# A change to a kernel

A Trainium2 kernel in Tile for eight cores. Each change is traced through the code before it is run; then its result is given, and at the end why.

## The inputs

From the reference program:

~~~python
D_MODEL = 1024
BATCH = 1
SEQ = 1024
DEPTH = 1
N_BRANCH = 4
MIX = D_MODEL // 4
ML_HEADS = 4
ML_DH = MIX // ML_HEADS
ML_CHUNK = 64
GLA_HEADS = 4
GLA_DH = MIX // GLA_HEADS
GLA_RANK = 16
GLA_TAU = 16.0
GLA_CHUNK = 16
CONF_WIDTH = 31
SC_WIDTH = 3
FFN_WIDTH = 3
FFN_HIDDEN = ((8 * D_MODEL // 3 + 255) // 256) * 256
EPS = 1e-6
IN_SPLITS = (
    ("ml_q", MIX), ("ml_k", MIX), ("ml_v", MIX), ("ml_o", MIX),
    ("ml_i", ML_HEADS), ("ml_f", ML_HEADS),
    ("gla_q", MIX), ("gla_k", MIX), ("gla_v", MIX), ("gla_r", MIX), ("gla_a", GLA_RANK),
    ("conf", 2 * MIX),
    ("sc", 3 * MIX),
    ("gate", N_BRANCH * D_MODEL),
)
IN_WIDTH = sum(w for _, w in IN_SPLITS)
kernel_name = "hybrid_gated_mlstm_gla_conformer_shortconv_block"
_drawn_inputs = setup_float32
def setup_float32(seed: int = 0) -> dict:
    key = jax.random.key(0)
    keys = list(jax.random.split(key, 40))
    def nrm(shape, scale):
        return jax.random.normal(keys.pop(), shape, jnp.float32) * scale
    L = DEPTH
    D = D_MODEL
    return {
        "x": nrm((BATCH, SEQ, D), 1.0),
        "c": nrm((BATCH, D), 1.0),
        "ada_w": nrm((L, D, 6 * D), 0.5 * D ** -0.5),
        "ada_b": nrm((L, 6 * D), 0.02),
        "tm_pre_g": 1.0 + nrm((L, D), 0.05),
        "tm_post_g": 1.0 + nrm((L, D), 0.05),
        "cm_pre_g": 1.0 + nrm((L, D), 0.05),
        "cm_post_g": 1.0 + nrm((L, D), 0.05),
        "w_in": nrm((L, D, IN_WIDTH), D ** -0.5),
        "ml_i_bias": nrm((L, ML_HEADS), 0.1),
        "ml_f_bias": 3.0 + nrm((L, ML_HEADS), 0.5),
        "ml_norm_g": 1.0 + nrm((L, MIX), 0.05),
        "w_ml_out": nrm((L, MIX, D), MIX ** -0.5),
        "gla_w_a2": nrm((L, GLA_RANK, MIX), GLA_RANK ** -0.5),
        "gla_a_bias": nrm((L, MIX), 0.1),
        "gla_norm_g": 1.0 + nrm((L, MIX), 0.05),
        "w_gla_out": nrm((L, MIX, D), MIX ** -0.5),
        "conf_dw_w": nrm((L, CONF_WIDTH, MIX), CONF_WIDTH ** -0.5),
        "conf_dw_b": nrm((L, MIX), 0.02),
        "conf_ln_g": 1.0 + nrm((L, MIX), 0.05),
        "conf_ln_b": nrm((L, MIX), 0.02),
        "w_conf_out": nrm((L, MIX, D), MIX ** -0.5),
        "conf_out_b": nrm((L, D), 0.02),
        "sc_dw_w": nrm((L, SC_WIDTH, MIX), SC_WIDTH ** -0.5),
        "w_sc_out": nrm((L, MIX, D), MIX ** -0.5),
        "merge_gate_b": nrm((L, N_BRANCH * D), 0.02),
        "w_o": nrm((L, D, D), D ** -0.5),
        "ffn_w_up": nrm((L, D, 2 * FFN_HIDDEN), D ** -0.5),
        "ffn_dw_w": nrm((L, FFN_WIDTH, 2 * FFN_HIDDEN), FFN_WIDTH ** -0.5),
        "ffn_w_down": nrm((L, FFN_HIDDEN, D), FFN_HIDDEN ** -0.5),
    }
def setup_float32(seed=0):
    import zlib
    import numpy as np
    out = dict(_drawn_inputs(seed))
    spreads = {}
    factors = {'tm_post_g': 3.828,
     'cm_pre_g': 2.903,
     'cm_post_g': 3.894,
     'ml_i_bias': 64.0,
     'ml_norm_g': 8.0,
     'gla_a_bias': 8.0,
     'gla_norm_g': 8.0,
     'conf_dw_b': 8.0,
     'conf_ln_g': 8.0,
     'conf_ln_b': 40.845,
     'conf_out_b': 29.215,
     'merge_gate_b': 8.0}
    for name, (base, spread) in spreads.items():
        noise = np.random.default_rng([zlib.crc32(name.encode()), seed]).standard_normal(out[name].shape)
        drawn = base * np.exp(spread * noise) if base else spread * noise
        out[name] = __import__('jax').numpy.asarray(drawn.astype(out[name].dtype))
    for name, factor in factors.items():
        out[name] = (out[name] * factor).astype(out[name].dtype)
    return out
def setup_inputs():
    return {k: jnp.asarray(v).astype(jnp.bfloat16) for k, v in setup_float32(0).items()}
~~~

## The kernel

This version passes the check below. Parts that the changes do not touch are left out, as marked.

~~~python
import numpy as np
import ml_dtypes
import concourse.bass as bass
import concourse.tile as tile
from concourse import mybir
from concourse import replica_groups as rgm
from concourse.libnrt import PhysicalAddress
BF = mybir.dt.bfloat16
F = mybir.dt.float32
I16 = mybir.dt.int16
A = mybir.ActivationFunctionType
O = mybir.AluOpType
X = mybir.AxisListType.X
ds = bass.ds
G8 = [list(range(8))]
EPS = 1e-6
NEG = -1e30
HW = 352
def input_shard_spec():
    return {
        "x": (None, ("core_a", "core_b", "hbm"), None),
        "c": (None, ("core_a", "core_b", "hbm")),
        "ada_w": (None, ("core_a", "core_b", "hbm"), None),
    }
def _consts():
    bf = ml_dtypes.bfloat16
    s = np.arange(128)[:, None]
    t = np.arange(128)[None, :]
    cb = np.zeros((128, 3, 128), np.float32)
    cb[:, 0] = np.eye(128)
# ... lines 31 to 45 left out
def kernel(tc, ins, outs):
    nc = tc.nc
    V, S, P, T = nc.vector, nc.scalar, nc.gpsimd, nc.tensor
# ... lines 49 to 54 left out
    with tc.sbuf_pool(name="sb", bufs=1) as sb, tc.psum_pool(name="ps", bufs=1) as ps:
        def psum(shape, dt, tag, bufs, name):
            return ps.tile(shape, dt, tag=tag, bufs=bufs, name=name)
        def mm(shape, name, dt=F):
            return psum(shape, dt, "mm", 4, name)
        def sm(shape, name, dt=F):
            return psum(shape, dt, "sm", 4, name)
        def t_(shape, dt, name, **k):
            return sb.tile(shape, dt, name=name, **k)
        live = []
        cap_now = [3.3]
        def ld(out, in_, cost=0.0, q=None, cap=None):
            cap = cap or cap_now[0]
            d = (q or nc.sync).dma_start(out=out, in_=in_)
            if cost:
                tot = 0.0
                for prev, c_ in reversed(live):
                    tot += c_
                    if tot >= cap:
                        tc.add_manual_dep(d.ins, prev.ins.name,
                                          mybir.DependencyInfo(mybir.DependencyClass.Sync, mybir.DependencyReason.DATA),
                                          reason="bounded DMA backlog")
                        break
                live.append((d, cost))
            return d
        def v128(name):
            return ins[name][0, :].rearrange("(r c) -> r c", c=128)
        c_sb = t_([128, 1], BF, "c_sb")
        ada_d = ins["ada_w"][0, :, :]
        ada_t = t_([128, 2048], BF, "ada_t")
        cb = t_([128, 3, 128], BF, "cb")
        R0 = t_([64, 128], BF, "R0")
        w_in = ins["w_in"][0, :, :].rearrange("(k p) c -> p k c", p=128)
        w1 = [t_([128, 8, 128], BF, f"w1_{j}") for j in range(3)]
        wg = [t_([128, 8, 128], BF, f"wg{b}") for b in range(4)]
        x_own = t_([128, 1024], BF, "x_own")
        ld(c_sb[:], ins["c"][0, :].rearrange("(p o) -> p o", o=1))
        for i in range(2):
            ld(x_own[:, 512 * i:512 * i + 512], ins["x"][0, :, 512 * i:512 * i + 512], 0.4)
        ld(ada_t[:], ada_d[:, 0:2048], 1.6)
        pid = nc.sync.partition_id()
        offs = [pid * 128, pid * 128 + 1032, pid * 128 + 2072 + (pid // 4) * 256]
        wsm = t_([128, 8, 80], BF, "wsm")
        R1 = t_([68, 128], BF, "R1")
        R3 = t_([64, 128], BF, "R3")
        warm_in = t_([128, 512], BF, "warm_in")
        R2 = t_([32, 128], BF, "R2")
        ifb = t_([36, 2], BF, "ifb")
        for z in (wsm, R3, ifb):
            P.memset(z[:], 0.0)
        wa2 = t_([16, 256], BF, "wa2")
        cf = t_([4, 644], F, "cf")
        mk = t_([128, 128], I16, "mk")
        co = t_([128, 32], F, "co")
        cob = t_([128, 1024], BF, "cob")
        ada_r = t_([128, 4096], BF, "ada_r", tag="w_up_s")
        ident, ones, negm = cb[:, 0, :], cb[:, 1, :], cb[:, 2, :]
        ndexp, ones4, d4 = cf[:, 0:512], cf[:, 512:640], cf[:, 640:644]
        oneh, ngm, nj0 = co[:, 0:8], co[:, 8:16], co[:, 16:24]
        def load_w1(j):
            for k in (0, 4):
                ld(w1[j][:, k:k + 4], w_in[:, k:k + 4, ds(offs[j], 128)], 0.75)
        def load_wg(b):
            for k in (0, 4):
                ld(wg[b][:, k:k + 4], w_in[:, k:k + 4, ds(pid * 128 + 3352 + 1024 * b, 128)], 0.75)
        ld(cb[:], cb_d[:, :, :], 0.3)
        ld(R0[0:8, :], v128("tm_pre_g"))
        ld(R0[8:56, :], v128("ada_b"))
        def row(r0, n, src):
            ld(R3[r0:r0 + n, :], src)
        ld(wsm[:, :, 0:8], w_in[:, :, 1024:1032], 0.45)
        ld(wsm[:, :, 64:80], w_in[:, :, 2056:2072], 0.45)
        load_w1(0)
        ld(R1[0:6, :], ins["sc_dw_w"][0, :, :].rearrange("k (r c) -> (k r) c", c=128))
        ld(R1[6:68, :], ins["conf_dw_w"][0, :, :].rearrange("k (r c) -> (k r) c", c=128))
        load_w1(1)
        ld(ifb[0:4, 0:1], ins["ml_i_bias"][0, :].rearrange("(p o) -> p o", o=1))
        ld(ifb[32:36, 1:2], ins["ml_f_bias"][0, :].rearrange("(p o) -> p o", o=1))
        ld(wa2[:], ins["gla_w_a2"][0, :, :])
        row(36, 2, v128("gla_a_bias"))
        row(32, 2, v128("ml_norm_g"))
        row(34, 2, v128("gla_norm_g"))
        row(38, 2, v128("conf_dw_b"))
        row(40, 2, v128("conf_ln_g"))
        row(42, 2, v128("conf_ln_b"))
        row(44, 4, ins["merge_gate_b"][0, :].rearrange("(b d) -> b d", b=4)[:, ds(pid * 128, 128)])
        load_w1(2)
        ld(cf[:], cf_d[:, :])
        ld(co[:], co_d[ds(pid, 1), :].to_broadcast([128, 32]))
        load_wg(3)
        ld(mk[:], mk_d[:, :])
        row(8, 8, v128("tm_post_g"))
        row(16, 8, v128("cm_pre_g"))
        row(24, 8, v128("cm_post_g"))
        load_wg(2)
        on1 = t_([128, 128], F, "on1")
        epsh = t_([128, 8], F, "epsh")
        epsc = t_([128, 1], F, "epsc")
        cbias = t_([128, 2], F, "cbias")
        nz = t_([4, 128], F, "nz")
        qzm = t_([128, 2, 2, 128], BF, "qzm")
        qzg = t_([128, 2, 2, 128], BF, "qzg")
        vaug = t_([128, 4, 65], BF, "vaug")
        ATg = t_([128, 4, 128], BF, "ATg")
        pay = t_([128, 140], F, "pay")
        sA = t_([128, 8, 128], BF, "sA")
        sB = t_([128, 8, 128], BF, "sB")
        sC = t_([128, 8, 160], BF, "sC")
        rA = t_([128, 8, 128], BF, "rA")
        rB = t_([128, 8, 128], BF, "rB")
        rC = t_([128, 8, 160], BF, "rC")
        V.memset(warm_in[:], 0.0)
        V.memset(epsc[:], EPS)
        keep = tc.keep_in_program_order
        keep(S.preload_act_table_set("natural_log_exp_and_others"))
        def a2a(dst, src, pat="R p S f -> S p R f"):
            with tc.collective(replica_groups=G8, shared_outs=[dst], sems=1) as cc:
                inc = cc.remote_dma_broadcast_einops(dst, src, remote_sem=cc.sems[0], rearrange=pat)
                cc.wait_inc(cc.sems[0], inc, acquire=[dst])
        def ag(dst, src):
            with tc.collective(replica_groups=G8, shared_outs=[dst], sems=1) as cc:
                inc = cc.remote_dma_broadcast_einops(dst, src, remote_sem=cc.sems[0], repeat="R p f -> S p R f")
                cc.wait_inc(cc.sems[0], inc, acquire=[dst])
        ET = mybir.EngineType
        with tc.manual_schedule(engines={ET.PE, ET.Activation, ET.DVE, ET.Pool}):
            ce = t_([128, 4], F, "ce")
            S.activation(ce[:, 0:1], c_sb[:], A.Exp, scale=-1.0)
            V.tensor_scalar(out=ce[:, 1:2], in0=ce[:, 0:1], scalar1=1.0, scalar2=None, op0=O.add)
            V.reciprocal(ce[:, 2:3], ce[:, 1:2])
            cs = t_([128, 1], BF, "cs")
            V.tensor_tensor(out=cs[:], in0=ce[:, 2:3], in1=c_sb[:], op=O.mult)
            G1 = t_([128, 8], F, "G1")
            ssq = t_([128, 4], F, "ssq")
            rs = t_([128, 2], F, "rs")
            jk = t_([128, 1024], BF, "jk", tag="gs1")
            xs = t_([128, 1024], BF, "xs", tag="gs0")
            xn = [t_([128, 4, 128], BF, f"xn{i}", tag=f"gs{2 + i}") for i in range(2)]
            hT = t_([128, 4, 8, 2, 128], BF, "hT", tag="bigB0")
            pw = mm([128, 512], "warm")
            for i in range(7):
                T.matmul(pw[:], warm_in[:, 0:128], warm_in[:], start=True, stop=True)
            S.activation(jk[:, 0:512], x_own[:, 0:512], A.Square, accum_out=ssq[:, 0:1])
            V.scalar_tensor_tensor(out=jk[:, 512:1024], in0=x_own[:, 512:1024], scalar=1.0, in1=x_own[:, 512:1024],
                                   op0=O.mult, op1=O.mult, accum_out=ssq[:, 1:2])
            V.tensor_scalar(out=ssq[:, 2:3], in0=ssq[:, 1:2], scalar1=1.0 / 1024, scalar2=EPS, op0=O.mult, op1=O.add)
            S.activation(rs[:, 0:1], ssq[:, 0:1], A.Ln, scale=1.0 / 1024, bias=ssq[:, 2:3])
            S.activation(rs[:, 1:2], rs[:, 0:1], A.Exp, scale=-0.5)
            for i in range(2):
                V.tensor_scalar(out=xs[:, 512 * i:512 * i + 512], in0=x_own[:, 512 * i:512 * i + 512], scalar1=rs[:, 1:2], scalar2=None, op0=O.mult)
            def mod_mm(w, n, name):
                pm = sm([128, 32], "pm" + name)
                for i in range(n):
                    T.matmul(pm[:, i:i + 1], w[:, 128 * i:128 * i + 128], cs[:], start=True, stop=True)
                mine = t_([128, n], F, "mm" + name)
                V.tensor_copy(mine[:], pm[:, 0:n])
                ev = t_([128, 8, n], F, "me" + name)
                res = t_([128, n], F, "mr" + name)
                def fin(bias):
                    V.tensor_reduce(out=res[:], in_=ev[:].rearrange("p r i -> p i r"), axis=X, op=O.add)
                    V.tensor_tensor(out=res[:], in0=res[:], in1=bias, op=O.add)
                return res, ev, mine, fin
            mod_t, ev_t, mine_t, fin_t = mod_mm(ada_t, 16, "t")
            def to_cols(R, n, name):
                v = t_([128, n], F, name)
                pv = sm([128, n], "pv", BF)
                T.transpose(pv[:], R[0:n, :], ident[0:n, 0:n])
                V.tensor_copy(v[:], pv[:])
                return v
            SH1 = mod_t[:, 0:8]
            cw = t_([128, 68], BF, "cw")
            xTo = t_([128, 8, 128], BF, "xTo")
            xsq = t_([128, 8, 128], BF, "xsq", tag="wsq")
            hTo = t_([128, 8, 128], BF, "hTo")
            px = [mm([128, 4, 128], "px", BF) for _ in range(2)]
            for k in range(8):
                T.transpose(px[k // 4][:, k % 4, :], xs[:, 128 * k:128 * k + 128], ident)
            V.tensor_copy(xn[0][:], px[0][:])
            S.activation(xn[1][:], px[1][:], A.Copy)
            dsts = [hT[:, c].rearrange("p s k t -> p s (k t)") for c in range(4)]
            with tc.collective(replica_groups=G8, shared_outs=[ev_t[:]] + dsts, sems=5) as cc:
                incs = [cc.remote_dma_broadcast_einops(ev_t[:], mine_t[:], remote_sem=cc.sems[4], repeat="R p f -> S p R f")]
                for c in range(4):
                    src = xn[c // 2][:, 2 * (c % 2):2 * (c % 2) + 2].rearrange("p k t -> p (k t)")
                    incs.append(cc.remote_dma_broadcast_einops(dsts[c], src, remote_sem=cc.sems[c], repeat="R p f -> S p R f"))
                cc.wait_inc(cc.sems[4], incs[0], acquire=[ev_t[:]])
                for c in range(4):
                    cc.wait_inc(cc.sems[c], incs[c + 1], acquire=[dsts[c]])
            v0 = to_cols(R0, 56, "v0")
            pxo = sm([128, 8, 128], "pxo", BF)
            for k in range(8):
                T.transpose(pxo[:, k, :], x_own[:, 128 * k:128 * k + 128], ident)
            S.activation(xTo[:], pxo[:], A.Copy)
            S.activation(xsq[:], xTo[:], A.Square)
            V.memset(R2[:], 0.0)
            V.memset(cob[:], 0.0)
            V.memset(on1[:], 1.0)
            V.memset(epsh[:], -0.5)
            V.memset(cbias[:, 0:1], EPS)
            V.memset(cbias[:, 1:2], float(np.log(0.5)))
            V.memset(nz[:], 0.0)
            for q in (qzm, qzg):
                V.memset(q[64:128, :, 0, :], 0.0)
                V.memset(q[0:64, :, 1, :], 0.0)
            V.memset(vaug[:, :, 64:65], 1.0)
            V.memset(ATg[:], 0.0)
            V.memset(pay[:, 139:140], 0.0)
            V.memset(sC[:, 0, 0:32], 0.0)
            V.tensor_copy(wsm[:, :, 32:36], wsm[:, :, 4:8])
            pvw = sm([128, 68], "pvw", BF)
            T.transpose(pvw[:], R1[:], ident[0:68, 0:68])
            V.tensor_copy(cw[:, 0:6], pvw[:, 0:6])
            V.tensor_scalar(out=cw[:, 6:68], in0=pvw[:, 6:68], scalar1=0.5, scalar2=None, op0=O.mult)
            pxx = sm([128, 128], "pxx")
            for k in range(8):
                T.matmul(pxx[:], ones, xsq[:, k, :], start=k == 0, stop=k == 7)
            sxx = t_([128, 128], F, "sxx")
            S.activation(sxx[:], pxx[:], A.Copy)
            pw = sm([128, 512], "warm")
            for i in range(4):
                T.matmul(pw[:], ident, warm_in[:], start=True, stop=True)
            fin_t(v0[:, 8:24])
            V.scalar_tensor_tensor(out=G1[:], in0=mod_t[:, 8:16], scalar=1.0, in1=v0[:, 0:8], op0=O.add, op1=O.mult)
            for k in range(8):
                if k < 4:
                    V.tensor_scalar(out=hTo[:, k, :], in0=xn[0][:, k, :], scalar1=G1[:, k:k + 1], scalar2=SH1[:, k:k + 1], op0=O.mult, op1=O.add)
                else:
                    S.activation(hTo[:, k, :], xn[1][:, k - 4, :], A.Identity, scale=G1[:, k:k + 1], bias=SH1[:, k:k + 1])
            def modulate(k):
                o = hT[:, k // 2, :, k % 2, :]
                V.tensor_scalar(out=o, in0=o, scalar1=G1[:, k:k + 1], scalar2=SH1[:, k:k + 1], op0=O.mult, op1=O.add)
            wbg = t_([128, 8, 256], BF, "wbg", tag="ada_t")
            ld(wbg[:], w_in[:, :, 2584:2840], 1.6)
            hv = t_([128, 16], F, "hv")
            dg = t_([128, 68, 128], BF, "dg", tag="bigD")
            def diag(eng, i0):
                eng.tensor_tensor(out=dg[:, i0:i0 + 4, :], in0=ident.unsqueeze(1).to_broadcast([128, 4, 128]),
                                  in1=cw[:, i0:i0 + 4].unsqueeze(2).to_broadcast([128, 4, 128]), op=O.mult)
            for i0 in range(0, 32, 4):
                diag(P, i0)
            cap_now[0] = 1.5
            for q in range(4):
                ld(ada_r[:, 1024 * q:1024 * q + 1024], ada_d[:, 2048 + 1024 * q:3072 + 1024 * q], 0.8)
            load_wg(1)
            load_wg(0)
            ld(cob[0:1, :], ins["conf_out_b"][:, :])
            wouts = []
            xa = [t_([128, 4, 1024], BF, f"w_b{h}", tag=f"bigA{h}") for h in range(2)]
            for i, nm in enumerate(("w_sc_out", "w_conf_out", "w_gla_out", "w_ml_out")):
                w = xa[i // 2][:, 2 * (i % 2):2 * (i % 2) + 2, :]
                for k in range(2):
                    ld(w[:, k], ins[nm][0, 128 * k:128 * k + 128, :], 0.8)
                wouts.append(w)
            w_sc, w_conf, w_gla, w_ml = wouts
            w_o = t_([128, 8, 1024], BF, "w_o_s")
            for k in range(8):
                ld(w_o[:, k], ins["w_o"][0, 128 * k:128 * k + 128, :], 0.8)
                if k < 6:
                    g, j = k // 3, k % 3
                    n = 128 if j < 2 else 96
                    ld(R2[9 * g + 3 * j:9 * g + 3 * j + 3, 0:n], ins["ffn_dw_w"][0, :, :][:, ds(pid * HW + 2816 * g + 128 * j, n)])
            dn_d = ins["ffn_w_down"][0, :, :].rearrange("(s r) d -> r s d", r=HW)
            w_dn = []
            def load_dn(j, tag):
                r0, r1 = ((0, 128), (128, 256), (256, 352))[j]
                w = t_([128, 8, 1024], BF, f"w_dn{j}", tag=tag)
                for s4 in range(8):
                    ld(w[0:r1 - r0, s4], dn_d[r0:r1, s4, :], 0.8)
                w_dn.append(w)
            def proj(w, h, name, k0=0, k1=8, p_=None):
                p_ = p_ or mm([128, 512], name)
                for kt in range(k0, k1):
                    T.matmul(toks(p_), w[:, kt, :], hT[:, kt // 2, 4 * h:4 * h + 4, kt % 2, :], start=kt == 0, stop=kt == 7)
                return p_
            def toks(p_):
                return p_[:].rearrange("p (s t) -> p s t", s=4)
            gs = [t_([128, 8, 128], BF, f"gs{i}") for i in range(4)]
            gr = [t_([128, 8, 128], BF, f"gr{i}") for i in range(4)]
            def gate(b, h):
                return proj(wg[b], h, "p2")
            def gate_fin(b, h, p2):
                S.activation(gs[b][:, 4 * h:4 * h + 4, :], toks(p2), A.Tanh, scale=0.5, bias=hv[:, b:b + 1])
            def a2a_many(pairs):
                with tc.collective(replica_groups=G8, shared_outs=[d[:] for d, _, _ in pairs], sems=len(pairs)) as cc:
                    incs = []
                    for i, (d, s_, kind) in enumerate(pairs):
                        kw = {"rearrange": "R p S f -> S p R f"} if kind else {"repeat": "R p f -> S p R f"}
                        incs.append(cc.remote_dma_broadcast_einops(d[:], s_[:], remote_sem=cc.sems[i], **kw))
                    for i, (d, _, _) in enumerate(pairs):
                        cc.wait_inc(cc.sems[i], incs[i], acquire=[d[:]])
            prow = sm([128, 128], "prow")
            for kt in range(8):
                T.matmul(prow[0:80, :], wsm[:, kt, :], hTo[:, kt, :], start=kt == 0, stop=kt == 7)
            rows = t_([4, 9, 128], F, "rows", tag="prod")
            ifb32 = t_([36, 2], F, "ifb32")
            V.tensor_copy(ifb32[:], ifb[:])
            pi, pf = prow[0:4, :], prow[32:36, :]
            ab, mn, ee, ll, lf, bl, zz, cm, ml_ = [rows[:, i, :] for i in range(9)]
            a_sb = t_([16, 128], BF, "a_sb")
            pAB = [mm([128, 512], "p1") for _ in range(4)]
            def ab_step(k0, k1):
                for kt in range(k0, k1):
                    modulate(kt)
                    for i in range(4):
                        proj(w1[i // 2], i % 2, "p1", kt, kt + 1, pAB[i])
            ab_step(0, 2)
            V.tensor_scalar(out=mn, in0=pf, scalar1=ifb32[32:36, 1:2], scalar2=0.0, op0=O.add, op1=O.min)
            V.tensor_copy(a_sb[:], prow[64:80, :])
            S.activation(ab, pf, A.Abs, bias=ifb32[32:36, 1:2])
            S.activation(ee, ab, A.Exp, scale=-1.0)
            S.activation(ll, ee, A.Ln, bias=1.0)
            ab_step(2, 4)
            v1 = to_cols(R3, 48, "v1")
            V.tensor_scalar(out=hv[:, 0:4], in0=v1[:, 44:48], scalar1=0.5, scalar2=None, op0=O.mult)
            V.tensor_scalar(out=hv[:, 4:8], in0=v1[:, 32:36], scalar1=0.5, scalar2=None, op0=O.mult)
            V.tensor_scalar(out=hv[:, 8:12], in0=v1[:, 40:44], scalar1=0.5, scalar2=None, op0=O.mult)
            pla = sm([128, 2, 128], "pla")
            for i in range(2):
                T.matmul(pla[:, i, :], wa2[:, 128 * i:128 * i + 128], a_sb[:], start=True, stop=True)
            ab_step(4, 6)
            V.tensor_tensor(out=lf, in0=mn, in1=ll, op=O.subtract)
            V.tensor_tensor_scan(bl, ones4[:, 0:128], lf, 0.0, O.mult, O.add)
            V.scalar_tensor_tensor(out=zz, in0=pi, scalar=ifb32[0:4, 0:1], in1=bl, op0=O.add, op1=O.subtract)
            V.tensor_tensor_scan(cm, nz[:], zz, -3e38, O.add, O.max)
            la = t_([128, 5, 2, 128], F, "la")
            for i in range(2):
                S.activation(la[:, 0, i, :], pla[:, i, :], A.Abs, bias=v1[:, 36 + i:37 + i])
            S.activation(la[:, 2], la[:, 0], A.Exp, scale=-1.0)
            S.activation(la[:, 3], la[:, 2], A.Ln, bias=1.0)
            for i in range(2):
                V.tensor_scalar(out=la[:, 1, i, :], in0=pla[:, i, :], scalar1=v1[:, 36 + i:37 + i], scalar2=0.0, op0=O.add, op1=O.min)
            V.tensor_tensor(out=ml_, in0=bl, in1=cm, op=O.add)
            ab_step(6, 8)
            for i, s_ in ((0, sA), (2, sB)):
                V.tensor_copy(s_[:, 0:4, :], toks(pAB[i]))
                S.activation(s_[:, 4:8, :], toks(pAB[i + 1]), A.Copy)
            a2a_many([(rA, sA, 1), (rB, sB, 1)])
            for i0 in range(32, 44, 4):
                diag(P, i0)
            sc4 = t_([4, 16], F, "sc4")
            V.tensor_scalar(out=sc4[:, 8:12], in0=d4, scalar1=cm[:, 127:128], scalar2=-1.0, op0=O.mult, op1=O.mult)
            V.tensor_scalar(out=sc4[:, 0:4], in0=d4, scalar1=ml_[:, 127:128], scalar2=None, op0=O.mult)
            V.tensor_scalar(out=sc4[:, 4:8], in0=d4, scalar1=bl[:, 127:128], scalar2=None, op0=O.mult)
            V.tensor_tensor(out=la[:, 4], in0=la[:, 1], in1=la[:, 3], op=O.subtract)
            bg = t_([128, 2, 128], F, "bgc")
            for i in range(2):
                V.tensor_tensor_scan(bg[:, i, :], on1[:], la[:, 4, i, :], 0.0, O.mult, O.add)
            pE = sm([128, 4, 128], "pE")
            T.matmul(pE[:], ident, negm.unsqueeze(1).to_broadcast([128, 4, 128]), start=True, stop=False)
            for h in range(4):
                T.matmul(pE[:, h, :], ndexp[:, 128 * h:128 * h + 128], cm, start=False, stop=h == 3)
            pS = sm([128, 24], "pS")
            T.matmul(pS[:, 12:16], zz, d4, start=True, stop=True)
            T.matmul(pS[:, 0:12], ones4[:, 0:128], sc4[:, 0:12], start=True, stop=True)
            p20 = proj(w1[2], 0, "p1")
            bg4 = bg[:].rearrange("p a (i s) -> p a i s", i=4)
            D3 = t_([128, 2, 320], F, "D3", tag="hx")
# ... lines 411 to 414 left out
            def decay(i):
                n = 32 * (i + 1)
                V.tensor_tensor(out=D3[:, :, o3[i]:o3[i] + n], in0=bg[:, :, n - 1:n].to_broadcast([128, 2, n]), in1=bg[:, :, 0:n], op=O.subtract)
# ... lines 418 to 424 left out
            PW = t_([128, 4, 128], BF, "PW")
# ... lines 426 to 428 left out
            S.activation(sC[:, 1:5, 0:32], toks(p20)[:, :, 96:128], A.Copy)
            V.tensor_scalar(out=qzm[0:64, :, 0, :], in0=rA[0:64, 0:2, :], scalar1=0.125, scalar2=None, op0=O.mult)
            V.tensor_scalar(out=qzm[64:128, :, 1, :], in0=rA[64:128, 0:2, :], scalar1=0.125, scalar2=None, op0=O.mult)
            pT = sm([128, 4, 128], "pT", BF)
            for i in range(4):
                T.transpose(pT[:, i, :], rA[:, 2 + i, :], ident)
            p21 = proj(w1[2], 1, "p1")
            ktm = t_([128, 256], BF, "ktm")
            vtg = t_([128, 256], BF, "vtg")
# ... lines 438 to 440 left out
            V.tensor_tensor(out=vw[:], in0=vaug[:], in1=wst[:].unsqueeze(2).to_broadcast([128, 4, 65]), op=O.mult)
            V.tensor_scalar(out=pay[:, 137:139], in0=bg[:, :, 127:128].rearrange("p a o -> p (a o)"), scalar1=1.0 / 16, scalar2=None, op0=O.mult)
            EqI = t_([128, 2, 128], BF, "EqI")
            D1 = t_([128, 2, 4, 32], F, "D1")
# ... lines 445 to 463 left out
            for a in range(2):
                T.matmul(pSt[:, a, :], ktm[:, 128 * a:128 * a + 128], vw[:, 2 * a:2 * a + 2, :], start=True, stop=True)
            V.tensor_copy(pm_[0:64], pSt[0:64, :, 0:65])
            V.tensor_copy(pm_[64:128], pSt[64:128, :, 65:130])
            pTg = sm([128, 4, 128], "pTg", BF)
            for i in range(2):
                T.transpose(pTg[:, i, :], rB[:, 4 + i, :], ident)
            for a in range(2):
                T.transpose(pTg[:, 2 + a, :], kB[:, a, 192:320], ident)
            kdt = t_([128, 2, 128], BF, "kdt")
            V.tensor_copy(kdt[:], pTg[:, 2:4, :])
# ... lines 475 to 477 left out
            for a in range(2):
                T.matmul(pSg[:, a, :], kdt[:, a, :], vtg[:, 128 * a:128 * a + 128], start=True, stop=True)
            V.tensor_copy(pg_[0:64], pSg[0:64, :, 0:64])
            S.activation(pg_[64:128], pSg[64:128, :, 64:128], A.Copy)
# ... lines 482 to 488 left out
            keep(S.preload_act_table_set("exp_and_others"))
            for i0 in (44, 48, 52):
                diag(P, i0)
            diag(V, 56)
            diag(V, 60)
            diag(V, 64)
            p31 = gate(3, 1)
            mod_r, ev_r, mine_r, fin_r = mod_mm(ada_r, 32, "r")
            w_up = t_([128, 8, 2, HW], BF, "w_up_s")
            up_d = ins["ffn_w_up"][0, :, :].rearrange("(k p) c -> p k c", p=128)
            for g in range(2):
                for k in range(0, 8, 2):
                    ld(w_up[:, k:k + 2, g, :], up_d[:, k:k + 2, ds(pid * HW + 2816 * g, HW)], 0.55)
            gate_fin(3, 0, p30)
            gate_fin(3, 1, p31)
            V.tensor_scalar(out=qzg[0:64, :, 0, :], in0=rB[0:64, 0:2, :], scalar1=0.125, scalar2=None, op0=O.mult)
            V.tensor_scalar(out=qzg[64:128, :, 1, :], in0=rB[64:128, 0:2, :], scalar1=0.125, scalar2=None, op0=O.mult)
            a2a_many([(gr[3], gs[3], 1), (ev_r, mine_r, 0)])
            pQ = sm([128, 2, 2, 128], "pQ")
            for a in range(2):
                T.matmul(pQ[:, a], rA[:, 2 + a, :], qzm[:, a], start=True, stop=True)
            pS2 = sm([128, 8], "pS2")
            T.matmul(pS2[:, 0:4], bl, d4, start=True, stop=True)
            T.matmul(pS2[:, 4:8], ml_, d4, start=True, stop=True)
            colv = t_([128, 8], F, "colv")
            S.activation(colv[:], pS2[:], A.Copy)
# ... lines 515 to 531 left out
            for h in range(4):
                T.matmul(pN[:, h, :], ATm[:, h, :], vaug[:, h, :], start=True, stop=True)
            pG = sm([128, 2, 2, 128], "pG")
            for a in range(2):
                T.matmul(pG[:, a], kA[:, a, :], qA[:, a], start=True, stop=True)
            for a in range(2):
                for i in range(1, 4):
                    n = 32 * i
                    T.matmul(pG[0:n, a, :, n:n + 32], kB[:, a, o3[i - 1]:o3[i - 1] + n], qB[:, a, :, n - 32:n],
                             start=True, stop=True, skip_group_check=True)
            nI = t_([128, 4, 65], F, "nI")
            S.activation(nI[:], pN[:], A.Copy)
            sw = t_([128, 2, 130], BF, "sw")
            V.tensor_tensor(out=sw[:], in0=rC[:, 4:6, 30:160], in1=rC[:, 6:8, 30:160], op=O.mult)
            V.copy_predicated(ATg[:], mk[:].unsqueeze(1).to_broadcast([128, 4, 128]), pG[:].rearrange("p a b t -> p (a b) t"))
            cu = t_([128, 2, 160], BF, "cu")
            V.scalar_tensor_tensor(out=cu[:], in0=cth[:], scalar=1.0, in1=rC[:, 0:2, :], op0=O.add, op1=O.mult)
            pbg = sm([128, 2, 128], "pbg")
            for i in range(2):
                for kt in range(8):
                    T.matmul(pbg[:, i, :], wbg[:, kt, 128 * i:128 * i + 128], hTo[:, kt, :], start=kt == 0, stop=kt == 7)
            scbg = t_([128, 2, 128], BF, "scbg")
            S.activation(scbg[:], pbg[:], A.Copy)
# ... lines 555 to 560 left out
            GM = t_([128, 10, 8], F, "GM")
# ... lines 562 to 570 left out
            L = t_([128, 6, 8], F, "Lw")
# ... lines 572 to 592 left out
            def prods(eng, c0, n, w_, j0, j1):
                nj = j1 - j0
                eng.tensor_tensor(out=prod[:, j0:j1, c0:c0 + 2 * n].rearrange("p j (a e) -> p j a e", a=2),
                                  in0=stb[:, j0:j1, c0:c0 + 2 * n].rearrange("p j (a e) -> p j a e", a=2),
                                  in1=w_[:, :, j0:j1].rearrange("p a j -> p j a").unsqueeze(3).to_broadcast([128, nj, 2, n]), op=O.mult)
# ... lines 598 to 601 left out
            V.tensor_tensor(out=cs3[:, 1], in0=cs3[:, 1], in1=cs3[:, 3], op=O.subtract)
            V.tensor_scalar(out=cs3[:, 2], in0=cs3[:, 3], scalar1=-1.0, scalar2=None, op0=O.mult)
            V.tensor_tensor(out=qI[:], in0=qzg[:], in1=EqI[:].unsqueeze(2).to_broadcast([128, 2, 2, 128]), op=O.mult)
            S.activation(ex3[:], cs3[:, 0:3], A.Exp)
# ... lines 606 to 610 left out
            def conv(i):
                for k in range(31):
                    T.matmul(pc[:, i, :], dg[:, 6 + 2 * k + i, :], cu[:, i, 2 + k:130 + k], start=k == 0, stop=k == 30)
# ... lines 614 to 631 left out
            for j in range(8):
                T.matmul(pC[:], ident, prod[:, j, :], start=j == 0, stop=j == 7)
            Cst = t_([128, 258], BF, "Cst")
            S.activation(Cst[:], pC[:], A.Copy)
# ... lines 636 to 640 left out
            def branch(b, w, u):
                pys = []
                for hh in range(2):
                    py = mm([128, 4, 128], "py")
                    for k4 in range(4):
                        kt = 4 * hh + k4
                        for i in range(2):
                            T.matmul(py[:, k4, :], w[:, i, 128 * kt:128 * kt + 128], u[:, i, :], start=i == 0,
                                     stop=(i == 1 and b != 2))
                        if b == 2:
                            T.matmul(py[:, k4, :], cob[:, 128 * kt:128 * kt + 128], ones, start=False, stop=True)
                    pys.append(py)
                return pys
            def gated(b, pys, hh, t=slice(0, 128)):
                hs = slice(4 * hh, 4 * hh + 4)
                V.scalar_tensor_tensor(out=mg[b][:, hs, t], in0=gr[b][:, hs, t], scalar=1.0, in1=pys[hh][:, :, t], op0=O.add, op1=O.mult)
            p10 = gate(1, 0)
            pX = sm([128, 4, 65], "pX")
            for h in range(4):
                a, b = h // 2, h % 2
                T.matmul(pX[:, h, :], qzm[:, a, b, :], Cst[:, 65 * a:65 * a + 65], start=True, stop=True)
            pO = sm([128, 4, 64], "pO")
            for h in range(4):
                a, b = h // 2, h % 2
                T.matmul(pO[:, h, :], ATg[:, h, :], vtg[:, 64 * h:64 * h + 64], start=True, stop=False)
                T.matmul(pO[:, h, :], qI[:, a, b, :], Cst[:, 130 + 64 * a:194 + 64 * a], start=False, stop=True)
            pct = sm([128, 2, 128], "pct", BF)
            for i in range(2):
                T.transpose(pct[:, i, :], cd[:, i, :], ident)
            H = t_([128, 8, 64], F, "H")
            hq = t_([128, 8, 64], F, "hq")
# ... lines 672 to 684 left out
            V.tensor_tensor(out=hx[:, 0], in0=hx[:, 0], in1=hx[:, 1], op=O.add)
            V.tensor_scalar(out=bag[:, 2:3], in0=bag[:, 1:2], scalar1=EPS, scalar2=None, op0=O.add)
            P.tensor_tensor(out=bag[:, 3:4], in0=bag[:, 2:3], in1=epsh[:, 0:1], op=O.pow)
            dn = hx[:, 0, :, 64:65].rearrange("p h o -> p (h o)")
            V.scalar_tensor_tensor(out=den[:, 0], in0=dn, scalar=-1.0, in1=dn, op0=O.mult, op1=O.max)
# ... lines 690 to 699 left out
            V.tensor_scalar(out=hs2[:, 0:4], in0=hss[:, 0, 0:4], scalar1=1.0 / 64, scalar2=EPS, op0=O.mult, op1=O.add)
            P.tensor_tensor(out=hss[:, 1], in0=hs2[:], in1=epsh[:], op=O.pow)
            V.tensor_tensor(out=Hn[:], in0=H[:], in1=hss[:, 1].unsqueeze(2).to_broadcast([128, 8, 64]), op=O.mult)
            V.tensor_tensor(out=og[:, 2:4], in0=og[:, 2:4], in1=rB[:, 6:8, :], op=O.mult)
# ... lines 704 to 707 left out
            for i in range(2):
                T.transpose(pcn[:, i, :], cn[:, 128 * i:128 * i + 128], ident)
            cv = t_([128, 2, 128], F, "cv")
            for i in range(2):
# ... lines 712 to 726 left out
            for i in range(4):
                T.transpose(pu[:, i, :], Hn[:, 2 * i:2 * i + 2, :].rearrange("p a b -> p (a b)"), ident)
            V.tensor_tensor(out=uT[:], in0=pu[:], in1=og[:], op=O.mult)
            keep(S.preload_act_table_set("natural_log_exp_and_others"))
            bc = [128, 8, 64]
            GB = [t_([128, 8, 64], BF, f"GB{i}", tag=("D1", "PW", "ATm")[i]) for i in range(3)]
# ... lines 733 to 737 left out
            def branch_t(b, w, u, t):
                py = mm([128, 8, 64], "py")
                for kt in range(8):
                    for i in range(2):
                        T.matmul(py[:, kt, :], w[:, i, 128 * kt:128 * kt + 128], u[:, i, t], start=i == 0, stop=(i == 1 and b != 2))
                    if b == 2:
                        T.matmul(py[:, kt, :], cob[:, 128 * kt:128 * kt + 128], ones[:, 0:64], start=False, stop=True)
                return py
            def gated_t(b, py, t):
                V.scalar_tensor_tensor(out=mg[b][:, :, t], in0=gr[b][:, :, t], scalar=1.0, in1=py[:], op0=O.add, op1=O.mult)
            def add_t(a, b, t):
                V.tensor_tensor(out=mg[a][:, :, t], in0=mg[a][:, :, t], in1=mg[b][:, :, t], op=O.add)
            def branches(t):
                return [branch_t(1, w_gla, uT[:, 2:4], t), branch_t(2, w_conf, uc, t), branch_t(0, w_ml, uT[:, 0:2], t)]
            def merge(ys, t, mid=None):
                gated_t(1, ys[0], t)
                add_t(1, 3, t)
                gated_t(2, ys[1], t)
                add_t(1, 2, t)
                if mid:
                    mid()
                gated_t(0, ys[2], t)
                add_t(0, 1, t)
# ... lines 761 to 763 left out
            def warm_on(rhs, n):
                pw = sm([128, 512], "warm")
                for i in range(n):
                    T.matmul(pw[:], ident, rhs, start=True, stop=True)
            warm_on(mg[1][:, :, 0:64], 3)
            mgd = mg[0]
# ... lines 770 to 780 left out
            def w_o_part(p3, h, d0):
                for i in range(p3.shape[1]):
                    for kt in range(8):
                        T.matmul(p3[:, i, :], w_o[:, kt, 128 * (d0 + i):128 * (d0 + i) + 128], mgd[:, kt, tsl[h]], start=kt == 0, stop=kt == 7)
            def colsum(sq):
                pq = sm([128, 64], "pq")
                for k in range(8):
                    T.matmul(pq[:], ones, sq[:, k, :], start=k == 0, stop=k == 7)
                return pq
            def rstd(src, i, scale, bias):
                S.activation(rst[:, i, 0, :], src, A.Ln, scale=scale, bias=cbias[:, 0:1])
                if bias is None:
                    S.activation(rst[:, i, 1, :], rst[:, i, 0, :], A.Exp, scale=-0.5)
                else:
                    S.activation(rst[:, i, 1, :], rst[:, i, 0, :], A.Exp, scale=-0.5, bias=bias)
                return rst[:, i, 1, :]
            def rows_(r_, n=8):
                return r_.unsqueeze(1).to_broadcast([128, n, 64])
            def post_sq(h, p3):
                n = p3[0].shape[1]
                sls = ((p3[0], slice(0, n)), (p3[1], slice(n, 8)))
                for p_, sl in sls:
                    S.activation(ysq[:, h, sl], p_[:], A.Square)
                    V.tensor_tensor(out=wy[:, h, sl], in0=p_[:], in1=GB[0][:, sl], op=O.mult)
                for p_, sl in sls:
                    S.activation(wsq[:, h, sl], wy[:, h, sl], A.Square)
                    V.tensor_tensor(out=wx[:, h, sl], in0=wy[:, h, sl], in1=xTo[:, sl, tsl[h]], op=O.mult)
            def post(h):
# ... lines 809 to 819 left out
                V.tensor_tensor(out=q, in0=q, in1=sxx[:, tsl[h]], op=O.add)
                V.tensor_scalar(out=q, in0=q, scalar1=0.0, scalar2=None, op0=O.max)
                r2 = rstd(q, 2 + h, 1.0 / 1024, None)
                V.tensor_tensor(out=x1h[:, :, tsl[h]], in0=wr[:, h], in1=xTo[:, :, tsl[h]], op=O.add)
# ... lines 824 to 835 left out
            def x1_tr(h):
                n = 62 if h == 0 else 66
                px1_ = sm([128, 8, 128], "px1", BF)
                for o_, t in ((0, slice(2, 64)),) if h == 0 else ((0, slice(64, 128)), (64, slice(0, 2))):
                    for d in range(8):
                        T.transpose(px1_[o_:o_ + t.stop - t.start, d, :], x1h[:, d, t], ident)
                S.activation(x1t[h][0:n, :], px1_[0:n].rearrange("p a b -> p (a b)"), A.Copy)
# ... lines 843 to 855 left out
            def mid_b():
                p3b = [sm([128, 6, 64], "p3b"), sm([128, 2, 64], "p3b")]
                w_o_part(p3b[0], 1, 0)
                w_o_part(p3b[1], 1, 6)
                load_dn(2, "w_o_s")
                post_sq(1, p3b)
            def end_b():
                for _ in post(1):
                    pass
                keep(S.preload_act_table_set("silu_and_others"))
            v2 = to_cols(R2, 18, "v2")
            U = [[t_([128, 1160], BF, f"U{j}{g}", tag=(f"w1_{j}", f"wg{j}")[g]) for g in range(2)] for j in range(3)]
# ... lines 868 to 873 left out
            NT = (62, 66)
            def up(h, j, between=None, after=None):
                M = 128 if j < 2 else 96
# ... lines 877 to 904 left out
            def up_act(h, j, accs):
                M = 128 if j < 2 else 96
# ... lines 907 to 942 left out
            def down_mm(h, acts, p_, d0, n_d):
                for d in range(d0, d0 + n_d):
                    for j in range(3):
                        M = 128 if j < 2 else 96
                        for s in range(8):
                            T.matmul(p_[:, d - d0, 0:NT[h]], w_dn[j][0:M, s, 128 * d:128 * d + 128], acts[j][0:M, s, :],
                                     start=(j == 0 and s == 0), stop=(j == 2 and s == 7))
            rcol = t_([128, 2, 2], F, "rcol")
            def down_sq(h, p_, d0, n_d):
                n, sl = NT[h], slice(d0, d0 + n_d)
                S.activation(fsq[:, sl, 0:n], p_[:, :, 0:n], A.Square)
                V.tensor_tensor(out=ob[h][:, sl], in0=p_[:, :, 0:n], in1=Gc[:, sl].unsqueeze(2).to_broadcast([128, n_d, n]), op=O.mult)
            dps = {}
            def down_tr(h, d0, n_d):
                n = NT[h]
                if h not in dps:
                    dps[h] = (sm([128, 8, 128], "po", BF), sm([128, 8], "pqf"))
                po, pq = dps[h]
                for k in range(d0, d0 + n_d):
                    T.matmul(pq[0:n, 0:1], fsq[:, k, 0:n], ones[:, 0:1], start=k == 0, stop=k == 7)
                for d in range(d0, d0 + n_d):
                    T.transpose(po[0:n, d, :], ob[h][:, d, :], ident)
# ... lines 965 to 1001 left out
~~~

## The check

Each version is built for the chip and then run in the instruction-level simulator with its race detector on. The run must end, and the outputs must be finite and agree with the reference within bounds. A version can fail by a data race, a semaphore race, a deadlock, NaN or inf, wrong values, a read of memory that it has not written, or a refusal by the build. The simulator fills memory that was never written with NaN and refuses most reads of bytes that still belong to an earlier tile. Tile gives a tile its slot at its first write; tiles of one tag take their slots in the order in which the code first writes them, while other ready work may be reordered; a deadlock over slots is found when the kernel is built.

## Change 1, to the kernel above

~~~diff
--- before.py
+++ after.py
@@ -88,7 +88,7 @@
         w1 = [t_([128, 8, 128], BF, f"w1_{j}") for j in range(3)]
         wg = [t_([128, 8, 128], BF, f"wg{b}") for b in range(4)]
         x_own = t_([128, 1024], BF, "x_own")
-        ld(c_sb[:], ins["c"][0, :].rearrange("(p o) -> p o", o=1))
+        ld(c_sb[:], ins["c"][0, :].rearrange("(p o) -> p o", o=1), q=nc.scalar)
         for i in range(2):
             ld(x_own[:, 512 * i:512 * i + 512], ins["x"][0, :, 512 * i:512 * i + 512], 0.4)
         ld(ada_t[:], ada_d[:, 0:2048], 1.6)
@@ -111,9 +111,9 @@
         ident, ones, negm = cb[:, 0, :], cb[:, 1, :], cb[:, 2, :]
         ndexp, ones4, d4 = cf[:, 0:512], cf[:, 512:640], cf[:, 640:644]
         oneh, ngm, nj0 = co[:, 0:8], co[:, 8:16], co[:, 16:24]
-        def load_w1(j):
+        def load_w1(j, cap=None):
             for k in (0, 4):
-                ld(w1[j][:, k:k + 4], w_in[:, k:k + 4, ds(offs[j], 128)], 0.75)
+                ld(w1[j][:, k:k + 4], w_in[:, k:k + 4, ds(offs[j], 128)], 0.75, cap=cap)
         def load_wg(b):
             for k in (0, 4):
                 ld(wg[b][:, k:k + 4], w_in[:, k:k + 4, ds(pid * 128 + 3352 + 1024 * b, 128)], 0.75)
@@ -125,27 +125,27 @@
         ld(wsm[:, :, 0:8], w_in[:, :, 1024:1032], 0.45)
         ld(wsm[:, :, 64:80], w_in[:, :, 2056:2072], 0.45)
         load_w1(0)
-        ld(R1[0:6, :], ins["sc_dw_w"][0, :, :].rearrange("k (r c) -> (k r) c", c=128))
-        ld(R1[6:68, :], ins["conf_dw_w"][0, :, :].rearrange("k (r c) -> (k r) c", c=128))
-        load_w1(1)
         ld(ifb[0:4, 0:1], ins["ml_i_bias"][0, :].rearrange("(p o) -> p o", o=1))
         ld(ifb[32:36, 1:2], ins["ml_f_bias"][0, :].rearrange("(p o) -> p o", o=1))
         ld(wa2[:], ins["gla_w_a2"][0, :, :])
         row(36, 2, v128("gla_a_bias"))
+        load_w1(1, 9.0)
         row(32, 2, v128("ml_norm_g"))
         row(34, 2, v128("gla_norm_g"))
         row(38, 2, v128("conf_dw_b"))
         row(40, 2, v128("conf_ln_g"))
         row(42, 2, v128("conf_ln_b"))
         row(44, 4, ins["merge_gate_b"][0, :].rearrange("(b d) -> b d", b=4)[:, ds(pid * 128, 128)])
+        row(8, 8, v128("tm_post_g"))
+        row(16, 8, v128("cm_pre_g"))
+        row(24, 8, v128("cm_post_g"))
         load_w1(2)
         ld(cf[:], cf_d[:, :])
         ld(co[:], co_d[ds(pid, 1), :].to_broadcast([128, 32]))
+        ld(R1[0:6, :], ins["sc_dw_w"][0, :, :].rearrange("k (r c) -> (k r) c", c=128))
+        ld(R1[6:68, :], ins["conf_dw_w"][0, :, :].rearrange("k (r c) -> (k r) c", c=128))
         load_wg(3)
         ld(mk[:], mk_d[:, :])
-        row(8, 8, v128("tm_post_g"))
-        row(16, 8, v128("cm_pre_g"))
-        row(24, 8, v128("cm_post_g"))
         load_wg(2)
         on1 = t_([128, 128], F, "on1")
         epsh = t_([128, 8], F, "epsh")
@@ -191,7 +191,7 @@
             xn = [t_([128, 4, 128], BF, f"xn{i}", tag=f"gs{2 + i}") for i in range(2)]
             hT = t_([128, 4, 8, 2, 128], BF, "hT", tag="bigB0")
             pw = mm([128, 512], "warm")
-            for i in range(7):
+            for i in range(9):
                 T.matmul(pw[:], warm_in[:, 0:128], warm_in[:], start=True, stop=True)
             S.activation(jk[:, 0:512], x_own[:, 0:512], A.Square, accum_out=ssq[:, 0:1])
             V.scalar_tensor_tensor(out=jk[:, 512:1024], in0=x_own[:, 512:1024], scalar=1.0, in1=x_own[:, 512:1024],
@@ -234,6 +234,11 @@
             with tc.collective(replica_groups=G8, shared_outs=[ev_t[:]] + dsts, sems=5) as cc:
                 incs = [cc.remote_dma_broadcast_einops(ev_t[:], mine_t[:], remote_sem=cc.sems[4], repeat="R p f -> S p R f")]
                 for c in range(4):
+                    if c == 2:
+                        P.memset(R2[:], 0.0)
+                        P.memset(cob[:], 0.0)
+                        P.memset(epsh[:], -0.5)
+                        P.memset(ATg[:], 0.0)
                     src = xn[c // 2][:, 2 * (c % 2):2 * (c % 2) + 2].rearrange("p k t -> p (k t)")
                     incs.append(cc.remote_dma_broadcast_einops(dsts[c], src, remote_sem=cc.sems[c], repeat="R p f -> S p R f"))
                 cc.wait_inc(cc.sems[4], incs[0], acquire=[ev_t[:]])
@@ -245,10 +250,7 @@
                 T.transpose(pxo[:, k, :], x_own[:, 128 * k:128 * k + 128], ident)
             S.activation(xTo[:], pxo[:], A.Copy)
             S.activation(xsq[:], xTo[:], A.Square)
-            V.memset(R2[:], 0.0)
-            V.memset(cob[:], 0.0)
             V.memset(on1[:], 1.0)
-            V.memset(epsh[:], -0.5)
             V.memset(cbias[:, 0:1], EPS)
             V.memset(cbias[:, 1:2], float(np.log(0.5)))
             V.memset(nz[:], 0.0)
@@ -256,22 +258,14 @@
                 V.memset(q[64:128, :, 0, :], 0.0)
                 V.memset(q[0:64, :, 1, :], 0.0)
             V.memset(vaug[:, :, 64:65], 1.0)
-            V.memset(ATg[:], 0.0)
             V.memset(pay[:, 139:140], 0.0)
             V.memset(sC[:, 0, 0:32], 0.0)
             V.tensor_copy(wsm[:, :, 32:36], wsm[:, :, 4:8])
-            pvw = sm([128, 68], "pvw", BF)
-            T.transpose(pvw[:], R1[:], ident[0:68, 0:68])
-            V.tensor_copy(cw[:, 0:6], pvw[:, 0:6])
-            V.tensor_scalar(out=cw[:, 6:68], in0=pvw[:, 6:68], scalar1=0.5, scalar2=None, op0=O.mult)
             pxx = sm([128, 128], "pxx")
             for k in range(8):
                 T.matmul(pxx[:], ones, xsq[:, k, :], start=k == 0, stop=k == 7)
             sxx = t_([128, 128], F, "sxx")
             S.activation(sxx[:], pxx[:], A.Copy)
-            pw = sm([128, 512], "warm")
-            for i in range(4):
-                T.matmul(pw[:], ident, warm_in[:], start=True, stop=True)
             fin_t(v0[:, 8:24])
             V.scalar_tensor_tensor(out=G1[:], in0=mod_t[:, 8:16], scalar=1.0, in1=v0[:, 0:8], op0=O.add, op1=O.mult)
             for k in range(8):
@@ -351,18 +345,23 @@
             ab, mn, ee, ll, lf, bl, zz, cm, ml_ = [rows[:, i, :] for i in range(9)]
             a_sb = t_([16, 128], BF, "a_sb")
             pAB = [mm([128, 512], "p1") for _ in range(4)]
-            def ab_step(k0, k1):
+            def ab_step(k0, k1, js=(0, 1)):
                 for kt in range(k0, k1):
-                    modulate(kt)
-                    for i in range(4):
+                    if 0 in js:
+                        modulate(kt)
+                    for i in [2 * j + h for j in js for h in range(2)]:
                         proj(w1[i // 2], i % 2, "p1", kt, kt + 1, pAB[i])
-            ab_step(0, 2)
+            ab_step(0, 4, (0,))
             V.tensor_scalar(out=mn, in0=pf, scalar1=ifb32[32:36, 1:2], scalar2=0.0, op0=O.add, op1=O.min)
             V.tensor_copy(a_sb[:], prow[64:80, :])
             S.activation(ab, pf, A.Abs, bias=ifb32[32:36, 1:2])
             S.activation(ee, ab, A.Exp, scale=-1.0)
             S.activation(ll, ee, A.Ln, bias=1.0)
-            ab_step(2, 4)
+            ab_step(0, 4, (1,))
+            pvw = sm([128, 68], "pvw", BF)
+            T.transpose(pvw[:], R1[:], ident[0:68, 0:68])
+            V.tensor_copy(cw[:, 0:6], pvw[:, 0:6])
+            V.tensor_scalar(out=cw[:, 6:68], in0=pvw[:, 6:68], scalar1=0.5, scalar2=None, op0=O.mult)
             v1 = to_cols(R3, 48, "v1")
             V.tensor_scalar(out=hv[:, 0:4], in0=v1[:, 44:48], scalar1=0.5, scalar2=None, op0=O.mult)
             V.tensor_scalar(out=hv[:, 4:8], in0=v1[:, 32:36], scalar1=0.5, scalar2=None, op0=O.mult)
~~~

### Trace

1. The hunks in diff order.
   - `c_sb` load: issued on `nc.scalar` instead of `nc.sync`.
   - `load_w1(j, cap=None)`: passes `cap` to `ld`. It affects only the manual dependencies of `w1[j]`.
   - Loads: R1's two loads move behind `co`; `load_w1(1, 9.0)` moves behind `row(36, ...)`; the rows 8, 16 and 24 of R3 move before `load_w1(2)`.
   - Warm matmuls into `pw` (tag "mm"): 7 become 9.
   - Memsets of `R2`, `cob`, `epsh`, `ATg`: move from V to P, inside the collective, at `c == 2`.
   - Removed before `pxx`: the `pvw` transpose (tag "sm") and both writes of `cw`. The second warm group of 4 matmuls (tag "sm") goes too.
   - `ab_step` gains `js`; its first two calls become `ab_step(0, 4, (0,))` and `ab_step(0, 4, (1,))`. The `pvw`/`cw` block reappears after the second, before `v1`.

2. `c_sb` on the scalar queue. The Trainium skill's DMA page allows plain HWDGE DMAs from SP and ACT alike. The load is issued once and precedes the `A.Exp` that reads `c_sb[:]`. Tile derives that read-after-write edge from the tile, not from the queue. It closes.

3. Does the cap of 9.0 upset the backlog edges? Costs before `load_w1(1, 9.0)`: 0.4 + 0.4 + 1.6 + 0.3 + 0.45 + 0.45 + 0.75 + 0.75 = 5.1. The first half sums 5.1 and the second 5.85, both under 9.0, so the loop `if tot >= cap` adds no edge. At `load_w1(2)` the cap is 3.3 again: backward 0.75 × 4 = 3.0, then 0.45 gives 3.45, an edge to the second `wsm` load, an earlier DMA. No edge points forward, so no cycle arises.

4. Moved loads against their zeroing. `for z in (wsm, R3, ifb): P.memset(z[:], 0.0)` still stands before every `row(...)`. R3's destinations are 8:32, 32:36 and so on, disjoint. R1[0:6] and R1[6:68] together cover all 68 partitions and are loaded well before either position of the transpose. It closes.

5. The warm matmuls. `T.matmul(pw[:], warm_in[:, 0:128], warm_in[:], start=True, stop=True)` runs nine times into one bank on one engine, each with start set. `warm_in` is written by `V.memset(warm_in[:], 0.0)` beforehand. Nothing reads `pw`. It closes.

6. The memsets on P. All four targets are SBUF tiles, so GpSimd's lack of PSUM access does not bear. First uses: `ld(cob[0:1, :], ...)` and the `ld(R2[9 * g ...` loads stand later in the code; `P.tensor_tensor(... in1=epsh[:, 0:1], op=O.pow)` and `V.copy_predicated(ATg[:], ...)` come much later. Does the GpSimd page's warning about unordered Q7 cores matter for `epsh`? The memset and the `pow` both work partition for partition on [128, ...], so each core reads what it wrote itself. The memsets sit between broadcasts c = 1 and c = 2 and touch neither source nor destination of the collective. The skill does not say that this is illegal. No fault shown.

7. `ab_step` split. Call `(0, 4, (0,))`: kt = 0 runs `modulate(0)`, then i in [0, 1] with `proj(w1[0], h, ..., 0, 1, pAB[0 or 1])`, start at kt = 0. The last trip, kt = 3, adds with start False. Call `(0, 4, (1,))`: no modulate, i in [2, 3], kt 0 to 3, start at kt = 0 in `pAB[2]` and `pAB[3]`. Are the k-slices modulated once? kt 0–3 by the first call, and 4–7 by the calls `ab_step(4, 6)` and `ab_step(6, 8)` with `js=(0, 1)`. Each hT slice is scaled exactly once, before its readers. All four groups have their own "mm" tile, so no first matmul clears another group's bits. Stop comes at kt = 7. It closes.

8. PSUM slots of tag "sm" around the new place. Sequence: pxx, prow, pvw, pv of `v1`, pla. `prow` stays live until `zz` reads `pi`. Live together at most: prow, pvw, pv, pla, four slots for four buffers; pvw and pv are freed by V copies standing before `pla`'s use. `pE` comes after `zz`. No slot cycle.

9. The removed `cw` writes: who reads `cw` between the old place and the new one? `cw = t_([128, 68], BF, "cw")` only names the tile. The writes are now `V.tensor_copy(cw[:, 0:6], pvw[:, 0:6])` and `V.tensor_scalar(out=cw[:, 6:68], ...)` after `ab_step(0, 4, (1,))`. Readers: `diag`, through `in1=cw[:, i0:i0 + 4].unsqueeze(2).to_broadcast([128, 4, 128])`. Its first calls are `for i0 in range(0, 32, 4): diag(P, i0)`, directly after `dg` is created, ahead of `prow`, `pAB` and every `ab_step`. Is that loop moved by the diff? The hunk ending at old line 277 leaves an offset of −6, and the next starts old 351, new 345, again −6. So nothing between is altered, and the loop stays where it was.

10. Run by hand: i0 = 0 reads cw[:, 0:4], i0 = 4 reads cw[:, 4:8], i0 = 16 reads 16:20, i0 = 28 reads 28:32. All eight precede both writes in the code. Could dependency tracking hold P until V writes `cw`? Tile's edges follow the traced access history. A read traced before a write makes the later write wait for the read, never the reverse. The block also runs under `manual_schedule` with Pool and DVE among its engines, so no reordering is asked for there. Could a left-out line write `cw` earlier? Every gap between the creation of `cw` and the `diag` loop is printed, and no write stands in it. So eight Pool instructions read a tile that nothing has written.

11. What the read meets: `cw` has received no first write, hence no written bytes. If the bytes were read anyway they would be NaN, and dg[:, 0:32] would carry them into the conv matmuls on `dg[:, 6 + 2 * k + i, :]`, but the unwritten read comes first. The remaining `diag` calls (32 onward, after `ab_step(6, 8)`) follow the writes and are sound.

12. Weighing. Steps 2 to 8 show no fault. Step 9 and 10 show one that is certain on every schedule: the Pool `diag` loop reads `cw[:, 0:32]` ahead of its only writers. The cw block moved behind the projection steps while its first eight readers stayed. Ranked first is the read of never-written memory; NaN would only be its consequence, and a refusal over the slot of an unwritten tile is the less likely form. The forecast is a failure as a read of unwritten memory.

Verdict before the run: it reads memory that it has not written, or goes out of bounds (chance of passing: 3 in 100).

### Result

The version read memory that it had not written, or went out of bounds.

~~~text
concourse.bass_interp.WorkerFailure: Worker process crashed during simulation: 2 (exit code 1), 3 (exit code 1), 4 (exit code 1), 6 (exit code 1), 7 (exit code 1), 8 (exit code 1)
Worker 2 raised RuntimeError: Attempt to read data for sbuf tensor cw_239 (id: 59) accessed memory that's uninitialized
(The other workers' errors are in this exception's `raised`, and on stderr.)
~~~

## Trying a fix

Step 10 found this fault: the tensor `cw_239` is `cw`, which workers such as 2 find uninitialized in the first Pool `diag` loop. The repair has to put that loop behind both `cw` writes; moving the loop, not the writes, keeps `R1` and its transpose late.

~~~diff
--- before.py
+++ after.py
@@ -284,6 +284,4 @@
                 eng.tensor_tensor(out=dg[:, i0:i0 + 4, :], in0=ident.unsqueeze(1).to_broadcast([128, 4, 128]),
                                   in1=cw[:, i0:i0 + 4].unsqueeze(2).to_broadcast([128, 4, 128]), op=O.mult)
-            for i0 in range(0, 32, 4):
-                diag(P, i0)
             cap_now[0] = 1.5
             for q in range(4):
@@ -363,4 +361,6 @@
             V.tensor_copy(cw[:, 0:6], pvw[:, 0:6])
             V.tensor_scalar(out=cw[:, 6:68], in0=pvw[:, 6:68], scalar1=0.5, scalar2=None, op0=O.mult)
+            for i0 in range(0, 32, 4):
+                diag(P, i0)
             v1 = to_cols(R3, 48, "v1")
             V.tensor_scalar(out=hv[:, 0:4], in0=v1[:, 44:48], scalar1=0.5, scalar2=None, op0=O.mult)
~~~

All eight early `diag` calls now read `cw[:, 0:32]` after both writes, and Tile makes Pool wait for Vector. They still precede `a2a_many` and the later `diag` calls, so no printed reader of `dg` comes too early. The Pool sends wait longer, yet nothing before them needs those sends. No tile is added. The remaining risk is a hidden fault in the memsets inside the collective or in a left-out line; a pass is likely. Chance of passing: 86 in 100.

The patched version passed the check.

The run confirms that moving the first `diag` loop behind both `cw` writes ends the failure; the patched version was not run on a chip. It cures the fault without a manual dependency. It gives up building `dg[:, 0:32]` on Pool ahead of the projection steps, and keeps the whole change. No other printed place needs mending. "workers such as 2" is too wide: six workers are listed, but the error printed is "Worker 2 raised RuntimeError".

## Why change 1 failed

The rule is that a read must stand behind the write that supplies it in the code, since tracked order follows the code and cannot bring a later write forward. That such a read fails comes from the check's statement on memory never written, with the message; that tracked order follows the code comes from step 10. In the passing kernel the same loop was safe because the `pvw`/`cw` block stood before it.

On a chip (not run) `dg[:, 0:32]` would be built from stale SBUF bytes, and `conv` uses `dg[:, 6 + 2 * k + i, :]`, so results would be wrong.

The trace in hindsight. The forecast was right. Steps 9 and 10 decided it, and they hold. Step 10's remark on `manual_schedule` rested on a guess about its effect, and the cause does not need it. The patched version keeps the queue, cap, memset and `ab_step` changes, which settles those doubts for the check only.

To carry over. When a change moves the block that fills a tile to a later place, list every read of that tile between the old place and the new one, including reads inside helper functions called there, such as `diag`.
